# Re-timing of the LoRA mix and matmul steps in the RWKV projections, and of the last layer-0 modulation slab, within the tile plan

A Trainium2 kernel in raw Bass, reviewed for correctness before it was run.

## The reference

~~~python
import math
import jax
import jax.numpy as jnp
from jax import lax
import numpy as np
D_MODEL = 1024
BATCH = 1
SEQ = 1024
DEPTH = 2
CHUNK = 64
N_MIXERS = 2
N_ATT_LAYERS = (DEPTH + 1) // 2
N_RWKV_LAYERS = DEPTH // 2
N_VRES = max(N_RWKV_LAYERS - 1, 0)
ATT_HEAD_DIM = 64
ATT_Q_HEADS = D_MODEL // ATT_HEAD_DIM
ATT_KV_HEADS = 4
ATT_GROUP = ATT_Q_HEADS // ATT_KV_HEADS
ATT_Q_DIM = ATT_Q_HEADS * ATT_HEAD_DIM
ATT_KV_DIM = ATT_KV_HEADS * ATT_HEAD_DIM
ATT_WINDOW = 128
WINDOW_CHUNKS = ATT_WINDOW // CHUNK
ROPE_THETA = 10000.0
MAX_POS_OFFSET = 4096
NEG_INF = -1e30
RWKV_HEAD = 64
RWKV_HEADS = D_MODEL // RWKV_HEAD
DECAY_LORA = 64
AAA_LORA = 64
MV_LORA = 32
GATE_LORA = 128
GN_EPS = 64e-5
FFN_HIDDEN = ((-(-8 * D_MODEL // 3) + 255) // 256) * 256
EPS = 1e-6
kernel_name = 'hybrid_swa_sink_rwkv7_adaln'
def _rms(x, g):
    xf = x.astype(jnp.float32)
    y = xf * lax.rsqrt(jnp.mean(xf * xf, axis=-1, keepdims=True) + EPS) * g.astype(jnp.float32)
    return y.astype(x.dtype)
def _modulate(h, shift, scale):
    return h * (1.0 + scale[:, None, :]) + shift[:, None, :]
def _rope(x, cos, sin):
    half = x.shape[-1] // 2
    x1, x2 = x[..., :half], x[..., half:]
    c = cos[:, :, None, :]
    s = sin[:, :, None, :]
    return jnp.concatenate([x1 * c - x2 * s, x2 * c + x1 * s], axis=-1)
def _band(t, nc):
    parts = [jnp.pad(t, ((0, 0), (j, 0), (0, 0), (0, 0), (0, 0)))[:, :nc]
             for j in range(WINDOW_CHUNKS - 1, -1, -1)]
    return jnp.concatenate(parts, axis=2)
def _attn_mixer(h, cos, sin, w_in, w_out, q_g, k_g, sinks):
    b, s, _ = h.shape
    nc = s // CHUNK
    qkv = h @ w_in
    q, k, v = jnp.split(qkv, [ATT_Q_DIM, ATT_Q_DIM + ATT_KV_DIM], axis=-1)
    q = q.reshape(b, s, ATT_Q_HEADS, ATT_HEAD_DIM)
    k = k.reshape(b, s, ATT_KV_HEADS, ATT_HEAD_DIM)
    v = v.reshape(b, s, ATT_KV_HEADS, ATT_HEAD_DIM)
    q = _rope(_rms(q, q_g).astype(jnp.float32), cos, sin) * (ATT_HEAD_DIM ** -0.5)
    k = _rope(_rms(k, k_g).astype(jnp.float32), cos, sin)
    q = q.astype(h.dtype).reshape(b, nc, CHUNK, ATT_KV_HEADS, ATT_GROUP, ATT_HEAD_DIM)
    kb = _band(k.astype(h.dtype).reshape(b, nc, CHUNK, ATT_KV_HEADS, ATT_HEAD_DIM), nc)
    vb = _band(v.reshape(b, nc, CHUNK, ATT_KV_HEADS, ATT_HEAD_DIM), nc)
    src = jnp.arange(nc)[:, None] - jnp.arange(WINDOW_CHUNKS - 1, -1, -1)[None, :]
    valid = jnp.repeat(src >= 0, CHUNK, axis=1)
    scores = jnp.einsum('bnqhgd,bnkhd->bnhgqk', q, kb).astype(jnp.float32)
    scores = jnp.where(valid[None, :, None, None, None, :], scores, NEG_INF)
    sink = sinks.astype(jnp.float32).reshape(1, 1, ATT_KV_HEADS, ATT_GROUP, 1, 1)
    m = jnp.maximum(scores.max(axis=-1, keepdims=True), sink)
    p = jnp.exp(scores - m)
    p = p / (p.sum(axis=-1, keepdims=True) + jnp.exp(sink - m))
    o = jnp.einsum('bnhgqk,bnkhd->bnqhgd', p.astype(vb.dtype), vb).reshape(b, s, ATT_Q_DIM)
    return o @ w_out
def _wkv7_scan(r, decay, k, v, kk, a):
    b = r.shape[0]
    def step(state, inp):
        r_t, w_t, k_t, v_t, kk_t, a_t = inp
        sk = jnp.einsum('bhij,bhj->bhi', state, kk_t)
        state = (state * w_t[:, :, None, :]
                 - sk[..., None] * (kk_t * a_t)[:, :, None, :]
                 + v_t[..., None] * k_t[:, :, None, :])
        y = jnp.einsum('bhij,bhj->bhi', state, r_t)
        return state, y
    seqs = tuple(jnp.moveaxis(t, 1, 0) for t in (r, decay, k, v, kk, a))
    s0 = jnp.zeros((b, RWKV_HEADS, RWKV_HEAD, RWKV_HEAD), jnp.float32)
    _, y = lax.scan(step, s0, seqs)
    return jnp.moveaxis(y, 0, 1)
def _rwkv_mixer(h, v_first, mu, w_rkv, w0, w1, w2, a0, a1, a2, g1, g2,
                k_k, k_a, r_k, ln_w, ln_b, w_out, v0=None, v1=None, v2=None):
    b, s, d = h.shape
    f32 = jnp.float32
    xx = jnp.pad(h, ((0, 0), (1, 0), (0, 0)))[:, :-1] - h
    mix = lambda idx: h + xx * mu[idx]
    x_rkv = h[None] + xx[None] * mu[:3, None, None, :]
    r, k, v = jnp.einsum('pbsd,pde->pbse', x_rkv, w_rkv).astype(f32)
    w = -jax.nn.softplus(-(w0 + jnp.tanh(mix(3) @ w1) @ w2).astype(f32)) - 0.5
    a = jax.nn.sigmoid((a0 + (mix(4) @ a1) @ a2).astype(f32))
    g = (jax.nn.sigmoid(mix(5) @ g1) @ g2).astype(f32)
    if v0 is None:
        v_first = v
    else:
        v = v + (v_first - v) * jax.nn.sigmoid((v0 + (x_rkv[2] @ v1) @ v2).astype(f32))
    heads = lambda t: t.reshape(b, s, RWKV_HEADS, RWKV_HEAD)
    kk = heads(k * k_k.astype(f32))
    kk = kk * lax.rsqrt(jnp.maximum(jnp.sum(kk * kk, axis=-1, keepdims=True), 1e-24))
    k = k * (1.0 + (a - 1.0) * k_a.astype(f32))
    decay = jnp.exp(-jnp.exp(w))
    y = _wkv7_scan(heads(r), heads(decay), heads(k), heads(v), kk, heads(a))
    mean = jnp.mean(y, axis=-1, keepdims=True)
    var = jnp.mean(jnp.square(y - mean), axis=-1, keepdims=True)
    y = ((y - mean) * lax.rsqrt(var + GN_EPS)).reshape(b, s, d) * ln_w.astype(f32) + ln_b.astype(f32)
    bonus = jnp.sum(heads(r) * heads(k) * r_k.astype(f32), axis=-1, keepdims=True) * heads(v)
    y = (y + bonus.reshape(b, s, d)) * g
    return y.astype(h.dtype) @ w_out, v_first
def _swiglu(h, w_in, w_out):
    gate, up = jnp.split(h @ w_in, 2, axis=-1)
    return (jax.nn.silu(gate) * up) @ w_out
def setup_inputs(seed: int = 0) -> dict:
    key = jax.random.key(seed)
    ks = iter(jax.random.split(key, 48))
    nrm = lambda shape, scale: jax.random.normal(next(ks), shape, jnp.float32) * scale
    D, F = D_MODEL, FFN_HIDDEN
    NA, NB, NV = N_ATT_LAYERS, N_RWKV_LAYERS, N_VRES
    x = nrm((BATCH, SEQ, D), 1.0)
    c = nrm((BATCH, D), 1.0)
    positions = (jnp.arange(SEQ, dtype=jnp.int32)[None, :]
                 + jax.random.randint(next(ks), (BATCH, 1), 0, MAX_POS_OFFSET, dtype=jnp.int32))
    return {
        'x': x,
        'c': c,
        'positions': positions,
        'ada_w': nrm((DEPTH, D, 6 * D), 0.5 * D ** -0.5),
        'ada_b': nrm((DEPTH, 6 * D), 0.1),
        'norm1_g': 1.0 + nrm((DEPTH, D), 0.1),
        'norm2_g': 1.0 + nrm((DEPTH, D), 0.1),
        'attn_w_in': nrm((NA, D, ATT_Q_DIM + 2 * ATT_KV_DIM), D ** -0.5),
        'attn_w_out': nrm((NA, ATT_Q_DIM, D), ATT_Q_DIM ** -0.5),
        'attn_q_norm': 1.0 + nrm((NA, ATT_HEAD_DIM), 0.1),
        'attn_k_norm': 1.0 + nrm((NA, ATT_HEAD_DIM), 0.1),
        'attn_sinks': nrm((NA, ATT_Q_HEADS), 1.0),
        'rk_mu': jax.random.uniform(next(ks), (NB, 6, D), jnp.float32),
        'rk_w_rkv': nrm((NB, 3, D, D), D ** -0.5),
        'rk_w0': jax.random.uniform(next(ks), (NB, D), jnp.float32, minval=-6.0, maxval=-1.0),
        'rk_w1': nrm((NB, D, DECAY_LORA), D ** -0.5),
        'rk_w2': nrm((NB, DECAY_LORA, D), 0.5 * DECAY_LORA ** -0.5),
        'rk_a0': nrm((NB, D), 0.1),
        'rk_a1': nrm((NB, D, AAA_LORA), D ** -0.5),
        'rk_a2': nrm((NB, AAA_LORA, D), 0.5 * AAA_LORA ** -0.5),
        'rk_v0': nrm((NV, D), 0.1),
        'rk_v1': nrm((NV, D, MV_LORA), D ** -0.5),
        'rk_v2': nrm((NV, MV_LORA, D), 0.5 * MV_LORA ** -0.5),
        'rk_g1': nrm((NB, D, GATE_LORA), D ** -0.5),
        'rk_g2': nrm((NB, GATE_LORA, D), GATE_LORA ** -0.5),
        'rk_k_k': 1.0 + nrm((NB, D), 0.1),
        'rk_k_a': 1.0 + nrm((NB, D), 0.1),
        'rk_r_k': nrm((NB, RWKV_HEADS, RWKV_HEAD), 0.1),
        'rk_ln_w': 1.0 + nrm((NB, D), 0.1),
        'rk_ln_b': nrm((NB, D), 0.01),
        'rk_w_out': nrm((NB, D, D), D ** -0.5),
        'ffn_w_in': nrm((DEPTH, D, 2 * F), D ** -0.5),
        'ffn_w_out': nrm((DEPTH, F, D), F ** -0.5),
    }
def reference(x, c, positions, ada_w, ada_b, norm1_g, norm2_g,
              attn_w_in, attn_w_out, attn_q_norm, attn_k_norm, attn_sinks,
              rk_mu, rk_w_rkv, rk_w0, rk_w1, rk_w2, rk_a0, rk_a1, rk_a2,
              rk_v0, rk_v1, rk_v2, rk_g1, rk_g2, rk_k_k, rk_k_a, rk_r_k,
              rk_ln_w, rk_ln_b, rk_w_out, ffn_w_in, ffn_w_out):
    inv_freq = ROPE_THETA ** (-jnp.arange(0, ATT_HEAD_DIM, 2, dtype=jnp.float32) / ATT_HEAD_DIM)
    ang = positions.astype(jnp.float32)[..., None] * inv_freq
    cos, sin = jnp.cos(ang), jnp.sin(ang)
    c_act = jax.nn.silu(c)
    v_first = None
    for i in range(DEPTH):
        mod = c_act @ ada_w[i] + ada_b[i]
        sh1, sc1, gt1, sh2, sc2, gt2 = jnp.split(mod, 6, axis=-1)
        h = _modulate(_rms(x, norm1_g[i]), sh1, sc1)
        j = i // N_MIXERS
        if i % N_MIXERS == 0:
            y = _attn_mixer(h, cos, sin, attn_w_in[j], attn_w_out[j],
                            attn_q_norm[j], attn_k_norm[j], attn_sinks[j])
        elif j == 0:
            y, v_first = _rwkv_mixer(h, v_first, rk_mu[j], rk_w_rkv[j], rk_w0[j], rk_w1[j], rk_w2[j],
                                     rk_a0[j], rk_a1[j], rk_a2[j], rk_g1[j], rk_g2[j],
                                     rk_k_k[j], rk_k_a[j], rk_r_k[j], rk_ln_w[j], rk_ln_b[j], rk_w_out[j])
        else:
            y, v_first = _rwkv_mixer(h, v_first, rk_mu[j], rk_w_rkv[j], rk_w0[j], rk_w1[j], rk_w2[j],
                                     rk_a0[j], rk_a1[j], rk_a2[j], rk_g1[j], rk_g2[j],
                                     rk_k_k[j], rk_k_a[j], rk_r_k[j], rk_ln_w[j], rk_ln_b[j], rk_w_out[j],
                                     rk_v0[j - 1], rk_v1[j - 1], rk_v2[j - 1])
        x = x + gt1[:, None, :] * y
        h = _modulate(_rms(x, norm2_g[i]), sh2, sc2)
        x = x + gt2[:, None, :] * _swiglu(h, ffn_w_in[i], ffn_w_out[i])
    return x
_drawn_inputs = setup_inputs
def setup_inputs(seed=0):
    import zlib
    import numpy as np
    out = dict(_drawn_inputs(seed))
    spreads = {}
    factors = {'attn_q_norm': 8.0,
     'attn_k_norm': 8.0,
     'attn_sinks': 8.0,
     'rk_w1': 6.696,
     'rk_w2': 7.556,
     'rk_a0': 7.789,
     'rk_ln_w': 3.381,
     'rk_ln_b': 40.963}
    for name, (base, spread) in spreads.items():
        noise = np.random.default_rng([zlib.crc32(name.encode()), seed]).standard_normal(out[name].shape)
        drawn = base * np.exp(spread * noise) if base else spread * noise
        out[name] = jnp.asarray(drawn.astype(out[name].dtype))
    for name, factor in factors.items():
        out[name] = (out[name] * factor).astype(out[name].dtype)
    return out
~~~

## The kernel before

This version passed the check below.

Parts that the change does not touch are left out, as marked.

~~~python
import itertools
import math
from contextlib import ExitStack
import numpy as np
import concourse.bass as bass
from concourse import mybir
F32 = mybir.dt.float32
F32R = mybir.dt.float32r
I32 = mybir.dt.int32
ALU = mybir.AluOpType
ACT = mybir.ActivationFunctionType
AX = mybir.AxisListType
P = 128
D = 1024
S = 1024
KC = D // P
HALF = 512
NH = S // HALF
DEPTH = 2
HEAD = 64
QCH = 8
KCH = 2
GROUP = 4
VDIM = 256
CHUNK = 64
NT = S // P
FH = 2816
FSTEP = 256
FITER = FH // FSTEP
FS = FSTEP // P
PAIRS = KC
LEVELS = [1, 2, 4, 8, 16, 32]
EPS = 1e-6
GN_EPS = 64e-5
NEG = -1e30
TWO_PI = 2.0 * math.pi
PI_A = 6.28125
PI_B = float(np.float32(0.0019350051879882812))
PI_C = float(np.float32(TWO_PI - PI_A - PI_B))
ROUND = 12582912.0
ANG_MAX = 3.1415925
LN_EXP = "natural_log_exp_and_others"
V_ADAB = 0
V_GAIN = V_ADAB + DEPTH * 6 * KC
V_MU = V_GAIN + 2 * DEPTH * KC
V_W0 = V_MU + 6 * KC
V_A0 = V_W0 + KC
V_KK = V_A0 + KC
V_KA = V_KK + KC
V_RK = V_KA + KC
V_LNW = V_RK + KC
V_LNB = V_LNW + KC
V_QKG = V_LNB + KC
V_C = V_QKG + QCH + KCH
V_SINK = V_C + KC
V_END = V_SINK + 16
C_IDENT = 0
C_ONES = C_IDENT + P
C_BLOCK = C_ONES + P
C_ROT = C_BLOCK + P
C_IDST = C_ROT + P
C_STRICT = C_IDST + CHUNK
C_CAUSAL = C_STRICT + CHUNK
C_FIRST = C_CAUSAL + CHUNK
C_LEVEL = C_FIRST + P
C_FREQ = C_LEVEL + len(LEVELS) * CHUNK
C_EPS = C_FREQ + 1
C_GNEPS = C_EPS + 1
C_END = C_GNEPS + 1
C_RESET = C_END
C_ALL = C_RESET + HALF
SIGNALS = """
# ... lines 73 to 99 left out
def build_program(nc, t):
    ctx = ExitStack()
    with ctx:
        stage = [0]
        def sb(name, shape, dt=F32, c=ctx):
            stage[0] += 1
            return c.enter_context(nc.sbuf_tensor(f"{name}_{stage[0]}", shape, dt))
# ... lines 107 to 113 left out
        for line in SIGNALS.split():
            names, _, unit = line.partition("*")
            made.append(Sig(ctx.enter_context(nc.semaphore(names.replace("/", "_or_"))), int(unit or 1)))
# ... lines 117 to 128 left out
        ps = ctx.enter_context(nc.psum_tensor("ps", [P, 8, HALF], F32))
# ... lines 130 to 134 left out
        tables = sig("tables", 16)
        def product(pe, out, w_hi, w_lo, x_hi, x_lo, kc=KC, first=True, last=True):
            for k in range(kc):
                pe.matmul(out, w_hi(k), x_hi(k), start=first and k == 0, stop=False)
                pe.matmul(out, w_hi(k), x_lo(k), start=False, stop=False)
                ins = pe.matmul(out, w_lo(k), x_hi(k), start=False, stop=last and k == kc - 1)
            return ins
        class Plan:
            RELEASE = {"out": "x_done", "down": "x_done", "gate": "silu_done", "up": "act_mul",
                       "qk": "raw_done", "v": "v_out", "ada": "mod_done", "rkv": "taken"}
            def __init__(self, banks):
                self.order, self.tiles, self.slots = [], [], []
# ... lines 147 to 160 left out
            def tile(self, kind, h, idx, use, cuts=()):
                signal = self.RELEASE[kind]
                n = self.counted(signal)
                if signal == "x_done":
                    self.x_count[h, idx] = n
                if kind == "ada":
                    self.mod_at[idx] = n
                self.turn += 1
                bank = self.banks[self.turn % len(self.banks)]
                g = len(self.tiles)
                self.tiles.append((kind, h, idx, use, bank, self.use_bank(bank, signal, n), n))
                for s in use:
                    self.slots[s][2] = g
                if kind in ("qk", "v", "out", "gate", "up"):
                    self.reader[h] = g + 1
                elif kind == "rkv":
                    self.reader[(3 * h + idx[0]) % 2] = g + 1
                elif kind == "down":
                    self.down_end = g + 1
                start, self.open = 0, True
                for stop in (*cuts, KC):
                    self.order.append(("part", g, start, stop))
                    if stop < KC:
                        self.between()
                    start = stop
                self.open, late, self.late = False, self.late, []
                self.add(*late)
                return g
            def add(self, *steps):
                for step in steps:
                    if self.late or step[0] == "slab" and self.open:
                        self.late.append(step)
                    elif step[0] == "slab":
                        self.tile("ada", 0, step[1], [])
                    else:
                        self.order.append(step)
            def between(self):
                if self.side:
                    self.add(*self.side.pop(0))
            def flush(self):
                while self.side:
                    self.between()
            def norm_steps(self, n, h, bank):
                i = len(self.norms)
                x = [self.x_count.get((h, k), 0) for k in range(KC)]
                self.norms.append((n, h, bank, self.use_bank(bank, "nln_done", i + 1), x, self.reader.get(h, 0)))
                head = [("square", i, 0)]
                for k in range(KC - 1):
                    head += [("square", i, k + 1), ("add", i, k)]
                return head + [("add", i, KC - 1)], [("root", i)], [("apply", i, k) for k in range(KC + 1)]
            def ada_steps(self, *slabs):
                out = []
                for i, slab in enumerate(slabs):
                    for k in range(KC):
                        out.append(("piece", self.pieces, slab, k))
                        self.pieces += 1
                        if k == KC // 2 - 1 and i:
                            out.append(("slab", slabs[i - 1]))
                return out + [("slab", slabs[-1])]
        def at_gaps(places, *lists):
            groups = [[] for _ in range(1 + max(max(at) for at in places))]
            for at, steps in zip(places, lists):
                for gap, group in zip(at, steps):
                    groups[gap] += group
            return groups
        def spread(steps, n):
            return [list(steps[i:i + n]) for i in range(0, len(steps), n)]
        def joined(*lists):
            return [sum(x, []) for x in itertools.zip_longest(*lists, fillvalue=[])]
        def ffn_tiles(plan, layer, h):
            def up(i, f, what):
                index = (layer * FITER * FS + i * FS + f) * 2 + (what == "up")
                plan.tile(what, h, i * FS + f, [plan.slot("ffn_w_in", index)])
                plan.between()
            for i in range(FITER + 1):
                if i < FITER:
                    up(i, 0, "gate")
                if i:
                    wide = [plan.slot("ffn_w_out", layer * FITER * FS + (i - 1) * FS + f) for f in range(FS)]
                    for d in range(KC):
                        plan.tile("down", h, d, wide)
                        if d % 4 == 3:
                            plan.between()
                if i < FITER:
                    up(i, 0, "up")
                    for f in range(1, FS):
                        up(i, f, "gate"), up(i, f, "up")
        def tail_plan(plan, layer, w_out, banks, norm_banks, ada=(), ada_later=()):
            n = 2 * layer + 1
            if layer:
                plan.add(*[("zsplit", 0, k) for k in range(KC)])
                plan.side = spread([("zsplit", 1, k) for k in range(KC)], 2) + [[("zback", 1)]]
            for h in range(NH):
                for d in range(KC):
                    plan.tile("out", h, d, [plan.slot(w_out, d)], cuts=(2, 4, 6) if plan.side and not h and not layer else ())
                    if layer and not h and not d:
                        plan.add(("zback", 0))
                    plan.between()
                plan.flush()
                if h == 0:
                    plan.banks = banks
                    head, root, rest = plan.norm_steps(n, 0, norm_banks[0])
                    plan.side = joined(spread(head, 8) + [root] + spread(rest, 2), [[], [], []] + spread(list(ada), 2))
            head, root, rest = plan.norm_steps(n, 1, norm_banks[1])
            plan.side = spread(head, 4) + [root] + spread(rest, 2) + spread(list(ada_later), 1)
            plan.ffn_norm = len(plan.norms) - NH
            for h in range(NH):
                ffn_tiles(plan, layer, h)
                plan.flush()
                if layer == 0 and h == 0:
                    head, root, rest = plan.norm_steps(2, 0, norm_banks[0])
                    makes, lows = mix_steps(plan, 0, [0])
                    plan.side = spread(head, 4) + [root] + spread(rest, 2)
                    plan.side += [[("lload", 0), ("edge", 0)], [("lload", 1)], [("lsplit", 0)], [("lsplit", 1)]]
                    plan.side += joined(makes, [[]] + lows)
            return plan
        def mix_steps(plan, h, mixes):
            makes, lows = [], []
            for k in range(KC):
                makes.append([])
                lows.append([])
                for n, mix in enumerate(mixes):
                    q = len(plan.mixes)
                    plan.mix_at[h, mix, k] = q
                    plan.mixes.append((h, mix, k, n == 0, plan.reader[(3 * h + mix) % 2] if mix < 3 else 0))
                    makes[-1].append(("mix", q))
                    lows[-1].append(("low", q))
            return makes, lows
        def projection_tiles(plan, norm_bank):
            gaps = 3 * KC
            plan.banks = [0, 1, 2, 4]
            spill = []
            for h in range(NH):
                for p in range(3):
                    n = 3 * h + p
                    plan.lora_bank.append(plan.use_bank(3, "lora1_act", n + 1))
                    for j in range(KC):
                        m = KC * n + j
                        plan.lora2_bank.append(plan.use_bank(5 + m % 2, "taken_lora", m + 1))
                    first = [("lora1", n, k) for k in range(KC)]
                    second = [[("lora2", n, j)] for j in range(KC)]
                    more, last = [], None
                    if p < 2:
                        makes, lows = mix_steps(plan, h, [p + 1, 3 + p])
                        at = [2 * k for k in range(KC)]
                        pairs = [a + b for a, b in zip(makes, lows)]
                        more.append((at, pairs))
                    else:
                        makes, lows = mix_steps(plan, h, [3 + p])
                        at = list(range(KC))
                        more += [(at, makes), ([k + 1 for k in at], lows)]
                    lag = at[-1] + 4
                    more += [([k + 3 for k in at], [[x] for x in first]), ([lag], [[("lact", n)]]),
                             ([lag + 2 + j for j in range(KC)], second)]
                    if n:
                        more += [([4], [[("lload", 2 * n + 1)]]), ([8], [[("lsplit", 2 * n + 1)]])]
                    if n < 5:
                        more += [([lag], [[("lload", 2 * n + 2)]]), ([max(lag + 4, gaps - 2)], [[("lsplit", 2 * n + 2)]])]
                    if n == 0:
                        head, root, rest = plan.norm_steps(2, 1, norm_bank)
                        more += [([2 + k for k in range(KC)], spread(head, 2)), ([16], [root])]
                    if n == 2:
                        makes, lows = mix_steps(plan, 1, [0])
                        at = [12 + 3 * k // 2 for k in range(KC)]
                        more += [([8], [[("edge", 1)]]), ([8 + k for k in range(5)], spread(rest, 2)), (at, makes),
                                 ([k + 1 for k in at], lows)]
                    own = at_gaps([x[0] for x in more], *[x[1] for x in more])
                    plan.side = joined(spill, own)
                    for j in range(KC):
                        plan.tile("rkv", h, (p, j), [plan.slot("w_rkv", p * KC + j)], cuts=(3, 6))
                        plan.between()
                    if n < 5:
                        spill, plan.side = plan.side, []
                    else:
                        plan.flush()
            return plan
        def attention_steps(plan, h):
            nu = NT
            for u in range(nu * h, nu * (h + 1)):
                plan.units.append(([plan.use_bank(4 + 2 * (u % 2) + s, "o_lo", u + 1) for s in range(2)], plan.reader[h]))
            last = nu * (h + 1)
            steps = [[("scores", nu * h)], [("scores", nu * h + 1)], [("weigh", nu * h), ("turn", nu * h)]]
            for u in range(nu * h, last):
                steps.append([("values", u)])
                if u + 1 < last:
                    steps.append([("weigh", u + 1)])
                if u + 2 < last:
                    steps[-1].append(("scores", u + 2))
                if u + 1 < last:
                    steps.append([("turn", u + 1)])
            return steps + [[("reload", h)]]
        def layer0_plan():
            plan = Plan([0, 1])
            plan.add(("cond",), ("rope",))
            norms = [plan.norm_steps(0, h, 6 + h) for h in range(NH)]
            plan.add(*norms[0][0], ("trig",), *norms[0][1])
            plan.add(*plan.ada_steps(1, 0), *norms[0][2])
            def aux():
                i = len(plan.aux)
                plan.aux.append((plan.use_bank(2, "q_rt", i + 1), plan.use_bank(3, "m2_done", i + 1)))
                return [("aux", i)]
            for h in range(NH):
                if h:
                    plan.side = attention_steps(plan, 0)
                else:
                    head, root, rest = norms[1]
                    plan.side = joined(spread(head, 6) + [root] + spread(rest, 2), spread(plan.ada_steps(2, 4, 3), 3))
                for n in range(QCH + KCH):
                    j = (QCH + n) % (QCH + KCH)
                    if n and plan.side:
                        plan.side[0] = aux() + plan.side[0]
                    elif n:
                        plan.side = [aux()]
                    plan.tile("qk", h, j, [plan.slot("wqk", j)], cuts=(3, 6) if h else (4,))
                    if h:
                        plan.between()
                use = [plan.slot("wv", i) for i in range(2)]
                plan.tile("v", h, 0, use)
                plan.add(*aux())
                plan.tile("v", h, 1, use)
                plan.flush()
                plan.add(("shift", h))
            plan.banks = [0, 1, 2]
            plan.side = attention_steps(plan, 1)
            ada = plan.ada_steps(5)
            tail_plan(plan, 0, "attn_w_out", [0, 1, 2, 4, 5, 6], (3, 7), ada, plan.ada_steps(*range(6, 12)))
            return projection_tiles(plan, 7)
        def layer_block(layer, plan, gate, first_slot=None):
            NW, AHEAD = 4, 2
            front = layer == 0
            NU = NH * NT
            HG = 2 * GROUP
            tiles, slots = plan.tiles, plan.slots
            top = []
            for kind, h, idx, use, bank, before, n in tiles:
                top.append(max([*use, top[-1] if top else 0]))
            half = [slice(h * HALF, (h + 1) * HALF) for h in range(NH)]
            gate2 = (6 * layer + 5) * KC
            with ExitStack() as c:
                hi, lo = sb("hi", [P, KC, S], F32R, c), sb("lo", [P, KC, S], F32R, c)
                ready = 1 if first_slot else 0
                with ExitStack() as landing:
                    wr = [sb(f"w{s}", [P, KC, P], c=landing) for s in range(ready, NW)]
                wl = [sb(f"wl{s}", [P, KC, P], F32R, c) for s in range(ready, NW)]
                wh = [sb(f"wh{s}", [P, KC, P], F32R, c) for s in range(ready, NW)]
                if ready:
                    wr, wl, wh = [first_slot[0], *wr], [first_slot[1], *wl], [first_slot[2], *wh]
                sq = [sb(f"sq{b}", [P, HALF], c=c) for b in range(2)]
                total = [sb(f"squares{h}", [P, HALF], c=c) for h in range(NH)]
                tn = [sb(f"t{b}", [P, HALF], c=c) for b in range(2)]
                if front:
                    cact, lf = sb("cact", [P, KC], c=c), sb("lora", [P, HALF], c=c)
                    with ExitStack() as pieces_at:
                        acc = [sb(f"ada_acc{b}", [P, D], c=pieces_at) for b in range(2)]
                        piece = [sb(f"piece{b}", [P, D], c=pieces_at) for b in range(4)]
                    with ExitStack() as landing:
                        xb = [sb(f"xx{b}", [P, HALF], c=landing) for b in range(2)]
                        sb("lora_at", [P, D], c=landing)
                        lr = [sb(f"lora_w{b}", [P, KC, P], c=landing) for b in range(2)]
                    sb("xx_at", [P, D], c=c)
                    lh, ll = sb("lora_hi", [P, HALF], F32R, c), sb("lora_lo", [P, HALF], F32R, c)
                    lwl = [sb(f"lora_wl{b}", [P, KC, P], F32R, c) for b in range(2)]
                    lwh = [sb(f"lora_wh{b}", [P, KC, P], F32R, c) for b in range(2)]
                with ExitStack() as c2:
                    if front:
                        cos, sin = sb("cos", [P, S], c=c2), sb("sin", [P, S], c=c2)
                        kb, vt = sb("keys", [P, KCH, S], c=c2), sb("vt", [P, NT, VDIM], c=c2)
                        vsh = piece[0][:, :].rearrange("p (a n) -> p a n", n=VDIM)
                        pb = [piece[1 + a][:, :].rearrange("p (s j n) -> p s j n", s=2, j=GROUP) for a in range(2)]
                        pt = [piece[3][:, b * HALF:(b + 1) * HALF].rearrange("p (j n) -> p j n", j=GROUP) for b in range(2)]
                        qraw = [sb(f"qk_raw{b}", [P, HALF], c=c2) for b in range(2)]
                        qsq, qrt, qm = (sb(x, [P, HALF], c=c2) for x in ("qk_sq", "qk_rt", "qk_m2"))
                        mx, nm, es, den = (sb(x, [P, 2, HG], c=c2) for x in ("mx", "nm", "es", "den"))
                        pos = kb[:, 0, :].bitcast(I32)
                        ang, turns, red = kb[:, 1, :], vt[:, 0:4, :].rearrange("p a n -> p (a n)"), vt[:, 4:8, :].rearrange("p a n -> p (a n)")
                with ExitStack() as c3:
                    ah, al = sb("act_hi", [P, FS, HALF], F32R, c3), sb("act_lo", [P, FS, HALF], F32R, c3)
                    sg = [sb(f"silu{b}", [P, HALF], c=c3) for b in range(2)]
                    af = [sb(f"act{b}", [P, HALF], c=c3) for b in range(2)]
                    hp = sb("h_prev", [P, KC, HALF + 1], c=c3) if front else None
                signals = {n: sig(n) for n in (
                    "whi wlo tile_done x_done silu_done act_mul act_hi act_done square_done add_done nms_done nln_done root_done "
                    "t_done n_hi n_lo mod_done mod_vec raw_done q_rt m2_done v_out o_lo taken taken_lora lora1_act").split()}
                whi, wlo, tile_done, x_done, silu_done, act_mul, act_hi, act_done, square_done, add_done, nms_done, nln_done, \
                    root_done, t_done, n_hi, n_lo, mod_done, mod_vec, raw_done, q_rt, m2_done, v_out, o_lo, taken, taken_lora, lora1_act = signals.values()
                w_in = [sig(f"w_in{s}", 16) for s in range(NW)]
                end, x_kept, z_hi, z_lo = sig("stored", 16), sig("x_kept", 16), sig("z_hi"), sig("z_lo")
                z_back = [sig(f"z_back{h}", 16) for h in range(NH)]
                cact_done, x_in, x_back, pos_in = sig("cact_done"), [sig(f"x_in{h}", 16) for h in range(NH)], [sig(f"x_back{h}", 16) for h in range(NH)], sig("pos_in", 16)
                piece_in, piece_done = [sig(f"piece_in{b}", 16) for b in range(4)], sig("piece_done")
                ang_step, red_done, trig_done = sig("ang_step"), sig("red_done"), sig("trig_done")
                aux_done, qln_done, m1_done, q_sum, q_out = sig("aux_done"), sig("qln_done"), sig("m1_done"), sig("q_sum"), sig("q_out")
                v_shifted, zeroed = [sig(f"v_shifted{h}", 16) for h in range(NH)], sig("v_zeroed")
                sc_done, masked, mx_step, nm_done = sig("sc_done"), sig("sc_masked"), sig("mx_step"), sig("nm_done")
                exp_done, den_step, p_done, o_hi = sig("exp_done"), sig("den_step"), sig("p_done"), sig("o_hi")
                tp_done, pt_out, pv_done = [[sig(f"{x}{b}") for b in range(2)] for x in ("tp_done", "pt_out", "pv_done")]
                edge_done, xx_done, mix_f, mix_hi, mix_lo = sig("edge_done"), sig("xx_done"), sig("mix_f"), sig("mix_hi"), sig("mix_lo")
                lora_k, lora1_hi, lora1_lo, lora2_done = sig("lora_k"), sig("lora1_hi"), sig("lora1_lo"), sig("lora2_done")
                lora_w_in, lora_w_hi, lora_w_lo = [sig(f"lora_w_in{b}", 16) for b in range(2)], sig("lora_w_hi"), sig("lora_w_lo")
                kept, kept_lora = [sig(f"kept{b}", 16) for b in range(2)], [sig(f"kept_lora{b}", 16) for b in range(2)]
                def scratch_of(a, h, j):
                    return t["scratch"][a, h * 8:(h + 1) * 8, :, j, :].rearrange("c p n -> p c n")
                def mixed(x, lora, h, mix, k):
                    return lora[:, k % 2, :] if mix >= 3 else x[:, k, half[(3 * h + mix) % 2]]
                def freed(before):
                    return signals[before[0]].at(before[1])
                def pair_bank(u, s):
                    return ps[:, 4 + 2 * (u % 2) + s, :].rearrange("p (j n) -> p j n", j=GROUP)
                def both_banks(u):
                    b = 4 + 2 * (u % 2)
                    return ps[:, b:b + 2, :].rearrange("p s (j n) -> p (s j) n", j=GROUP)
                def token_tile(u):
                    return slice((u // 2) * P, (u // 2 + 1) * P)
                def group_heads(u):
                    return slice((u % 2) * GROUP, (u % 2 + 1) * GROUP)
                with nc.Block() as block:
                    @block.sync
                    def _(sp):
                        loaded = [ready]
                        def load(upto):
                            while loaded[0] < min(upto + 1, len(slots)):
                                n = loaded[0]
                                name, index, last = slots[n]
                                if n >= NW:
                                    sp.wait_ge(*tile_done.at(slots[n - NW][2] + 1))
                                settle(sp)
                                sp.dma_start(wr[n % NW][:, :, :], t[name][index]).then_inc(*w_in[n % NW].up)
                                loaded[0] += 1
                        pieces = [(e[2], e[3]) for e in plan.order if e[0] == "piece"]
                        begun = [0]
                        def load_pieces(upto):
                            while begun[0] < min(upto + 1, len(pieces)):
                                n = begun[0]
                                slab, k = pieces[n]
                                sp.wait_ge(*piece_done.at(max(n - 3, 0)))
                                if slab == 5:
                                    sp.wait_ge(*o_lo.at(NU))
                                settle(sp)
                                sp.dma_start(piece[n % 4][:, :], t["ada_w"][slab, :, k, :]).then_inc(*piece_in[n % 4].up)
                                begun[0] += 1
                        def keep(i):
                            n, j = divmod(i, KC)
                            sp.wait_ge(*taken.at(i + 1))
                            settle(sp)
                            sp.dma_start(scratch_of(n % 3, n // 3, j), sg[i % 2][:, :].rearrange("p (c n) -> p c n", n=CHUNK)).then_inc(*kept[i % 2].up)
                        def keep_lora(i):
                            n, j = divmod(i, KC)
                            sp.wait_ge(*taken_lora.at(i + 1))
                            settle(sp)
                            sp.dma_start(scratch_of(3 + n % 3, n // 3, j), af[i % 2][:, :].rearrange("p (c n) -> p c n", n=CHUNK)).then_inc(*kept_lora[i % 2].up)
                        if front:
                            sp.dma_start(vec[:, :], t["vecs"]).then_inc(*tables.up)
                            sp.dma_start(con[:, :], t["consts"][:, 0:C_END]).then_inc(*tables.up)
                            sp.dma_start(pos, t["positions"]).then_inc(*pos_in.up)
                            sp.dma_start(xt[:, :, half[0]], t["xT"][:, :, half[0]]).then_inc(*x_in[0].up)
                        for step, *e in plan.order:
                            if step == "part" and e[1] == 0:
                                load(top[e[0]] + AHEAD + 1)
                            elif step == "piece":
                                load_pieces(e[0] + (3 if e[1] != 3 else min(3, KC - 1 - e[2])))
                                if e[0] == 13:
# ... lines 522 to 524 left out
                            elif step == "shift":
# ... lines 526 to 531 left out
                                sp.dma_start(vsh[CHUNK:P, :, :], vt[0:CHUNK, 4 * h:4 * h + 4, :]).then_inc(*v_shifted[h].up)
                                first = 1 if h == 0 else 0
                                sp.dma_start(vsh[0:CHUNK, first:4, :], vt[CHUNK:P, 4 * h + first - 1:4 * h + 3, :]).then_inc(*v_shifted[h].up)
                            elif step == "reload":
                                h, = e
# ... lines 537 to 620 left out
                    def _(act):
# ... lines 622 to 643 left out
                        for step, *e in plan.order:
# ... lines 645 to 677 left out
                            elif step == "lsplit":
                                n, = e
                                act.wait_ge(*lora_w_in[n % 2].at(n // 2 + 1))
                                act.activation(lwh[n % 2][:, :, :], lr[n % 2][:, :, :], ACT.Copy).then_inc(*lora_w_hi.up)
                            elif step == "lact":
                                n, = e
                                act.wait_ge(*lora_k.at(KC * (n + 1)))
# ... lines 685 to 747 left out
                    def _(pe):
                        def chunks(x, k0, k1):
                            return lambda k: x[:, k0 + k, :]
                        def gemm(g, start, stop):
# ... lines 752 to 758 left out
                            if kind == "down":
                                if idx == 0:
                                    pe.wait_ge(*act_done.at(((n - 1 - NH * KC) // KC + 1) * FS))
                                for f, s in enumerate(use):
                                    ins = product(pe, out, lambda k: wh[s % NW][:, idx, :], lambda k: wl[s % NW][:, idx, :],
                                                  lambda k: ah[:, f, :], lambda k: al[:, f, :], kc=1, first=f == 0, last=f == FS - 1)
                            elif kind == "ada":
                                pe.wait_ge(*piece_done.at(n * KC))
                                for j in range(KC):
                                    ins = pe.matmul(out[:, j:j + 1], acc[(n - 1) % 2][:, j * P:(j + 1) * P], con[:, C_ONES:C_ONES + 1], start=True, stop=True)
                            elif kind == "v":
                                for q in range(2):
                                    tok = slice(h * HALF + (2 * idx + q) * P, h * HALF + (2 * idx + q + 1) * P)
                                    for i, s in enumerate(use):
# ... lines 773 to 775 left out
                                        ins = product(pe, out[:, q * VDIM:(q + 1) * VDIM], lambda k: hi[:, 4 * i + k, tok], lambda k: lo[:, 4 * i + k, tok],
                                                      lambda k: w_hi[:, k, :], lambda k: w_lo[:, k, :], kc=4, first=i == 0, last=i == 1)
                            else:
                                s, x = use[0] % NW, half[(3 * h + idx[0]) % 2] if kind == "rkv" else half[h]
                                for k in range(start, stop):
# ... lines 781 to 790 left out
                                    ins = product(pe, out, lambda _: wh[s][:, k, :], lambda _: wl[s][:, k, :],
                                                  lambda _: hi[:, k, x], lambda _: lo[:, k, x], kc=1, first=k == 0, last=k == KC - 1)
                            if stop == KC:
                                ins.then_inc(*tile_done.up)
# ... lines 795 to 838 left out
                        for step, *e in plan.order:
# ... lines 840 to 850 left out
                            elif step == "lora1":
# ... lines 852 to 856 left out
                                product(pe, ps[:, 3, :], lambda _: lwh[0][:, k, :], lambda _: lwl[0][:, k, :], lambda _: ah[:, k % 2, :],
                                        lambda _: al[:, k % 2, :], kc=1, first=k == 0, last=k == KC - 1).then_inc(*lora_k.up)
                            elif step == "lora2":
                                n, j = e
# ... lines 861 to 876 left out
                    def _(dve):
                        def evict(g):
# ... lines 879 to 896 left out
                            elif kind == "v":
                                dve.wait_ge(*tile_done.at(g + 1))
                                dve.tensor_copy(vt[:, 4 * h + 2 * idx:4 * h + 2 * idx + 2, :],
                                                ps[:, bank, :].rearrange("p (q n) -> p q n", q=2)).then_inc(*v_out.up)
                            elif kind == "ada":
                                dve.wait_ge(*tile_done.at(g + 1))
                                cols = slice(idx * KC, (idx + 1) * KC)
# ... lines 904 to 985 left out
                        for step, *e in plan.order:
# ... lines 987 to 1045 left out
                            elif step == "low":
# ... lines 1047 to 1049 left out
                                dve.tensor_tensor(mixed(lo, al, h, mix, k), tn[q % 2][:, :], mixed(hi, ah, h, mix, k).bitcast(F32),
                                                  ALU.subtract).then_inc(*mix_lo.up)
                            elif step == "lact":
                                n, = e
                                dve.wait_ge(*lora1_act.at(n + 1))
# ... lines 1055 to 1095 left out
        def wkv_phase(first_slot):
# ... lines 1097 to 1099 left out
            NC = S // CHUNK
            W8 = [P, PAIRS, CHUNK]
            RING, NL, QP = 3, 2, PAIRS // 2
            BLK = CHUNK // 2 ** NL
            DP, DIAG = 2 * CHUNK // BLK * PAIRS, BLK + 1
            DSIZE = 2 * BLK * DIAG
            n_img, t_img = t["n_blocks"], t["t_blocks"]
            with ExitStack() as c:
# ... lines 1108 to 1131 left out
                DEC = math.exp(-0.5)
# ... lines 1133 to 1659 left out
        with ExitStack() as c:
            first_slot = sb("w0", [P, KC, P], c=c), sb("wl0", [P, KC, P], F32R, c), sb("wh0", [P, KC, P], F32R, c)
            wkv_phase(first_slot)
            plan = Plan([0, 1, 2, 4, 5, 6])
            layer_block(1, tail_plan(plan, 1, "rk_w_out", plan.banks, (3, 7)), (6 + 2) * KC, first_slot)
def constants():
    con = np.zeros((P, C_ALL), np.float32)
# ... lines 1667 to 1690 left out
def layout(x, c, positions, ada_w, ada_b, norm1_g, norm2_g,
           attn_w_in, attn_w_out, attn_q_norm, attn_k_norm, attn_sinks,
           rk_mu, rk_w_rkv, rk_w0, rk_w1, rk_w2, rk_a0, rk_a1, rk_a2,
           rk_v0, rk_v1, rk_v2, rk_g1, rk_g2, rk_k_k, rk_k_a, rk_r_k,
# ... lines 1695 to 1704 left out
    wk, wv = w_in[:, D:D + VDIM], w_in[:, D + VDIM:]
    w_out = np.asarray(attn_w_out[0]).reshape(16, HEAD, D)[order].reshape(D, D)
    vecs = np.concatenate(
        [cols(ada_b), np.concatenate([cols(g[l]) for l in range(DEPTH) for g in (norm1_g, norm2_g)], 1),
         cols(rk_mu[0]), cols(rk_w0[0]), cols(rk_a0[0]), cols(rk_k_k[0]), cols(rk_k_a[0]), cols(rk_r_k[0]),
         cols(rk_ln_w[0]), cols(rk_ln_b[0])]
        + [cols(np.tile(attn_q_norm[0], 2))] * QCH + [cols(np.tile(attn_k_norm[0], 2))] * KCH
# ... lines 1712 to 1719 left out
    arrays = {
# ... lines 1721 to 1726 left out
        "wv": wv.reshape(2, 4, P, VDIM).transpose(0, 2, 1, 3).reshape(2, P, KC, P),
        "attn_w_out": tiles(w_out),
        "w_rkv": np.concatenate([tiles(np.asarray(rk_w_rkv[0][p])) for p in range(3)]),
        "lora1": np.concatenate([tiles(m) for m in lora1]),
# ... lines 1731 to 1736 left out
def kernel(**inputs):
# ... lines 1738 to 1741 left out
    t = {k: nc.dram_tensor(f"in_{k}", a.shape, mybir.dt.from_np(a.dtype), kind="ExternalInput").ap()
         for k, a in arrays.items()}
    t["outT"] = nc.dram_tensor("outT", (P, KC, S), F32, kind="ExternalOutput").ap()
    t["scratch"] = nc.dram_tensor("scratch", (6, S // CHUNK, P, KC, CHUNK), F32, kind="Internal").ap()
    t["n_blocks"] = nc.dram_tensor("n_blocks", (2, 2 * PAIRS * HEAD * (CHUNK + 1)), F32, kind="Internal").ap()
    t["t_blocks"] = nc.dram_tensor("t_blocks", (2, 2, 2 * PAIRS * HEAD * (CHUNK + 1)), F32, kind="Internal").ap()
    t["x_kept"] = nc.dram_tensor("x_kept", (P, KC, S), F32, kind="Internal").ap()
# ... lines 1749 to 1753 left out
~~~

## The change

The plan hides small jobs in the gaps between large matmul tiles. The change moves each first-stage LoRA matmul further behind the mix that feeds it, except for h = 1, p = 2. It also spreads the first half's gate mixes over every second gap, so the tensor engine does not stall on them. The matmul of modulation slab 5 is taken off the end of the attention output tiles and put at the head of the later modulation work, which runs between the FFN tiles.

~~~diff
--- before.py
+++ after.py
@@ -301,17 +301,17 @@
                     second = [[("lora2", n, j)] for j in range(KC)]
                     more, last = [], None
                     if p < 2:
                         makes, lows = mix_steps(plan, h, [p + 1, 3 + p])
-                        at = [2 * k for k in range(KC)]
+                        at, behind = [2 * k for k in range(KC)], 4
                         pairs = [a + b for a, b in zip(makes, lows)]
                         more.append((at, pairs))
                     else:
                         makes, lows = mix_steps(plan, h, [3 + p])
-                        at = list(range(KC))
+                        at, behind = [(1 if h else 2) * k for k in range(KC)], 3 if h else 4
                         more += [(at, makes), ([k + 1 for k in at], lows)]
-                    lag = at[-1] + 4
-                    more += [([k + 3 for k in at], [[x] for x in first]), ([lag], [[("lact", n)]]),
+                    lag = at[-1] + behind + 1
+                    more += [([k + behind for k in at], [[x] for x in first]), ([lag], [[("lact", n)]]),
                              ([lag + 2 + j for j in range(KC)], second)]
                     if n:
                         more += [([4], [[("lload", 2 * n + 1)]]), ([8], [[("lsplit", 2 * n + 1)]])]
                     if n < 5:
@@ -381,10 +381,10 @@
                 plan.flush()
                 plan.add(("shift", h))
             plan.banks = [0, 1, 2]
             plan.side = attention_steps(plan, 1)
-            ada = plan.ada_steps(5)
-            tail_plan(plan, 0, "attn_w_out", [0, 1, 2, 4, 5, 6], (3, 7), ada, plan.ada_steps(*range(6, 12)))
+            *ada, last = plan.ada_steps(5)
+            tail_plan(plan, 0, "attn_w_out", [0, 1, 2, 4, 5, 6], (3, 7), ada, [last, *plan.ada_steps(*range(6, 12))])
             return projection_tiles(plan, 7)
         def layer_block(layer, plan, gate, first_slot=None):
             NW, AHEAD = 4, 2
             front = layer == 0
~~~

## The check

The check is the build for the chip, then a run in the instruction-level simulator with its race detector on. The run must end, and the outputs must be finite and agree with the reference within bounds. The ways it can end:

A. it passes
B. a data race: two accesses to the same memory (SBUF, PSUM or DRAM) that nothing orders, a PSUM bank conflict among them
C. a semaphore race: a wait that different increments can meet, or an increment or clear that is not ordered with a wait and can change what the wait sees
D. deadlock or hang: instructions wait on each other for ever, whether the build finds the cycle, the simulator stops, or the run times out
E. NaN or inf turns up in an output or on the way
F. wrong values: finite, but they differ from the reference by more than the check allows
G. a read of memory that was never written or still holds another tile's data, or an access out of bounds
H. the build refuses the kernel: no space, an operand or instruction that the hardware rules do not allow, or a check of the builder such as low-precision accumulation
I. the chip stops the program with an error

## The review, before the run

**Slab 5 against its consumer (first in time).** Slab 5 of layer 0 is the FFN gate: `gate2 = (6 * layer + 5) * KC`. Every `down` tile releases its bank through `x_done`, so each one is evicted into x with that gate.

Before the change, `ada_steps(5)` was 8 pieces plus the slab, or five groups of two after three empty groups. The slab therefore ran in gap 8 of the second half's eight `out` tiles, ahead of any FFN tile.

Now it heads `ada_later`, behind `spread(head, 4) + [root] + spread(rest, 2)`:
- `head` has 16 steps, which is 4 groups.
- `root` is 1 group.
- `rest` has 9 steps, which is 5 groups.

Slab 5 is therefore the 11th group.

The gaps of `ffn_tiles` for h = 0 count as follows:
- i = 0 gives gaps 1 to 4.
- At i = 1 the gate tile gives gap 5.
- The eight `down` tiles give gaps 6 and 7.
- The remaining three tiles give gaps 8 to 10.
- The gate tile of i = 2 gives gap 11.

All eight `down` tiles of i = 1 thus precede slab 5 in `plan.order`.

The vector engine evicts the `ada` tile (`cols = slice(idx * KC, ...)`), and by the structure of `evict` the `down` tiles too, both in plan order. The down eviction needs the sixth `mod_done` (slab order 1, 0, 2, 4, 3, 5), and `mod_at` exists to supply that count. The vector queue would then wait on an increment it issues itself, 12 tiles later. The tensor engine cannot run ahead to help, because six banks rotate and the down tiles are never released. If the hidden wait is absent, the gate columns are read unwritten.

**Mix numbering at n = 2.** Mix numbers `q` are handed out by `mix_steps` call order. `low` shows that `tn[q % 2]` is the working buffer.

For h = 0, p = 2, mix 5 takes Q..Q+7, now at gaps 0, 2, ..., 14, with lows one gap later. The next call takes Q+8..Q+15 for half 1. It is still placed at `12 + 3 * k // 2`, which is 12, 13, 15, and so on.

The two sequences used to be disjoint (0–7, then from 12). They now overlap:
- Gap 12 holds mix Q+6 and then mix Q+8. Both have the same parity, and low Q+6 comes only at gap 13.
- Mix Q+7 comes at gap 14, after Q+8 and Q+9.

Counted waits by `q` assume ascending order. Reusing `tn` for Q+8 needs low Q+6, which is later in the same vector queue. This is a second self-wait; without the wait, the buffer is overwritten early.

**Checked and sound.**
- Piece numbering is unchanged, because `ada_steps(5)` is still called before `ada_steps(6..11)`.
- Accumulators still alternate: slab 5 is the sixth ada tile and reads `acc[1]`. Slab 6 uses `acc[0]`, and slab 5 precedes all of slab 6's pieces.
- `ada_later` has 55 groups. With the 10 norm groups that is 65, within the 66 FFN gaps.
- For p < 2, `lag` is 19 and `lora2` reaches gap 28 of 24. Five groups spill into the next projection, as four did before.
- `lora1` at `at + behind` trails its low, and the two-slot `k % 2` LoRA operand still alternates. For p < 2 each `lora1` comes right with the mix two later, so this spot depends on hidden waits.
- For h = 1, p = 2 the spacing is exactly as before.
- Shapes, dtypes, allocations and arithmetic are untouched.

**Least trusted place:** the first group of `ada_later` against the eight `down` tiles of i = 1. After it comes the overlap of mix 5 with the half-1 mixes.

Chances: A 4%, B 3%, C 2%, D 79%, E 5%, F 2%, G 4%, H 1%, I 0%.

Forecast: D

## The result

The version deadlocked.

~~~text
DeadlockException: Deadlock detected!
simulate(): machine quiescent with 29 timeline(s) still parked — deadlock:
  core 0 I-12533: parked on SemWait { wait: SyncWait { sync_type: semaphore, id: 223, ant_name: Some("mod_done"), wait_mode: sem_ge_imm, wait_value: Some(7), wait_reg: None }, receive_overhead_ns: 11 }
  core 0 I-1765: parked on SemWait { wait: SyncWait { sync_type: semaphore, id: 207, ant_name: Some("whi"), wait_mode: sem_ge_imm, wait_value: Some(51), wait_reg: None }, receive_overhead_ns: 35 }
  core 0 I-1767: parked on DeviceAcquire { device: Engine { engine: Pool, component: WAIT_STAGE }, role: OTHER, parts: DeviceParts { mask: 65535, mode: 0 } }
  core 0 I-1769: parked on DeviceAcquire { device: Engine { engine: Pool, component: WAIT_STAGE }, role: OTHER, parts: DeviceParts { mask: 65535, mode: 0 } }
  core 0 I-1771: parked on DeviceAcquire { device: Engine { engine: Pool, component: WAIT_STAGE }, role: OTHER, parts: DeviceParts { mask: 65535, mode: 0 } }
  core 0 I-1773: parked on DeviceAcquire { device: Engine { engine: Pool, component: WAIT_STAGE }, role: OTHER, parts: DeviceParts { mask: 65535, mode: 0 } }
  core 0 I-1775: parked on DeviceAcquire { device: Engine { engine: Pool, component: WAIT_STAGE }, role: OTHER, parts: DeviceParts { mask: 65535, mode: 0 } }
  core 0 I-1777: parked on DeviceAcquire { device: Engine { engine: Pool, component: WAIT_STAGE }, role: OTHER, parts: DeviceParts { mask: 65535, mode: 0 } }
  core 0 I-1779: parked on DeviceAcquire { device: Engine { engine: Pool, component: WAIT_STAGE }, role: OTHER, parts: DeviceParts { mask: 65535, mode: 0 } }
  core 0 I-1781: parked on DeviceAcquire { device: Engine { engine: Pool, component: WAIT_STAGE }, role: OTHER, parts: DeviceParts { mask: 65535, mode: 0 } }
  core 0 I-1789: parked on DeviceAcquire { device: Engine { engine: Pool, component: ISSUE_QUEUE }, role: OTHER, parts: DeviceParts { mask: 65535, mode: 0 } }
  core 0 I-2911: parked on SemWait { wait: SyncWait { sync_type: semaphore, id: 220, ant_name: Some("t_done"), wait_mode: sem_ge_imm, wait_value: Some(26), wait_reg: None }, receive_overhead_ns: 4 }
  core 0 I-543: parked on SemWait { wait: SyncWait { sync_type: semaphore, id: 209, ant_name: Some("tile_done"), wait_mode: sem_ge_imm, wait_value: Some(59), wait_reg: None }, receive_overhead_ns: 0 }
  core 0 I-6312: parked on DeviceAcquire { device: Engine { engine: PE, component: WAIT_STAGE }, role: OTHER, parts: DeviceParts { mask: 65535, mode: 0 } }
  core 0 I-6312: parked on SemWait 
~~~

## The repair

A later version passed the same check. Against the failing version:

~~~diff
--- before.py
+++ after.py
@@ -256,19 +256,19 @@
                     if layer and not h and not d:
                         plan.add(("zback", 0))
                     plan.between()
                 plan.flush()
                 if h == 0:
                     plan.banks = banks
                     head, root, rest = plan.norm_steps(n, 0, norm_banks[0])
                     plan.side = joined(spread(head, 8) + [root] + spread(rest, 2), [[], [], []] + spread(list(ada), 2))
             head, root, rest = plan.norm_steps(n, 1, norm_banks[1])
-            plan.side = spread(head, 4) + [root] + spread(rest, 2) + spread(list(ada_later), 1)
+            plan.side = spread(list(ada_later[:1]), 1) + spread(head, 4) + [root] + spread(rest, 2) + spread(list(ada_later[1:]), 1)
             plan.ffn_norm = len(plan.norms) - NH
             for h in range(NH):
                 ffn_tiles(plan, layer, h)
                 plan.flush()
                 if layer == 0 and h == 0:
                     head, root, rest = plan.norm_steps(2, 0, norm_banks[0])
                     makes, lows = mix_steps(plan, 0, [0])
                     plan.side = spread(head, 4) + [root] + spread(rest, 2)
                     plan.side += [[("lload", 0), ("edge", 0)], [("lload", 1)], [("lsplit", 0)], [("lsplit", 1)]]
@@ -301,19 +301,19 @@
                     second = [[("lora2", n, j)] for j in range(KC)]
                     more, last = [], None
                     if p < 2:
                         makes, lows = mix_steps(plan, h, [p + 1, 3 + p])
                         at, behind = [2 * k for k in range(KC)], 4
                         pairs = [a + b for a, b in zip(makes, lows)]
                         more.append((at, pairs))
                     else:
                         makes, lows = mix_steps(plan, h, [3 + p])
-                        at, behind = [(1 if h else 2) * k for k in range(KC)], 3 if h else 4
+                        at, behind = list(range(KC)), 3
                         more += [(at, makes), ([k + 1 for k in at], lows)]
                     lag = at[-1] + behind + 1
                     more += [([k + behind for k in at], [[x] for x in first]), ([lag], [[("lact", n)]]),
                              ([lag + 2 + j for j in range(KC)], second)]
                     if n:
                         more += [([4], [[("lload", 2 * n + 1)]]), ([8], [[("lsplit", 2 * n + 1)]])]
                     if n < 5:
                         more += [([lag], [[("lload", 2 * n + 2)]]), ([max(lag + 4, gaps - 2)], [[("lsplit", 2 * n + 2)]])]
                     if n == 0:
~~~

## Which parts matter

Each of these was run through the same check:

- only the part of the repair at lines 265 to 265 (from `plan.side = spread(head, 4) + [root] + spread(rest, 2) + spread(list(a`) of the failing version: deadlocked, as before
- only the part of the repair at lines 310 to 310 (from `at, behind = [(1 if h else 2) * k for k in range(KC)], 3 if h else 4`) of the failing version: deadlocked, as before

## Why

Two independent orderings in the plan each deadlock. The printed run stops at the first one.

**First fault: slab 5 behind the down tiles.** The cause is `*ada, last = plan.ada_steps(5)` together with `[last, *plan.ada_steps(*range(6, 12))]`. In `tail_plan` the moved step queues behind `spread(head, 4) + [root] + spread(rest, 2)`, which is 4 + 1 + 5 = 10 groups. Slab 5 therefore runs at the 11th gap.

`ffn_tiles` uses gaps 1 to 4 at i = 0. Gap 5 follows the gate tile of i = 1, and the eight `down` tiles come next. Counting tiles from 1:
- 5 ada, 24 qk and v, and 16 out tiles make 45.
- Tiles 46–49 are i = 0, and tile 50 is the gate tile.
- Tiles 51–58 are the `down` tiles.
- Tile 63 is slab 5.

In code order the waiter comes first: the vector engine's eviction of tile 51. It needs the gate from slab 5 (`gate2 = (6 * layer + 5) * KC`). The holder is the eviction of tile 63, which is later in the same vector queue. So the vector engine waits on its own later increment. The tensor engine cannot pass tile 57, because tile 57 needs the bank of tile 51 back out of six.

The four semaphore waits printed in full fit if every count reads one above the plan's own:

| Signal | Parked at | Plan count | Meaning |
|---|---|---|---|
| `mod_done` | 7 | 6 | slab 5, in order 1, 0, 2, 4, 3, 5 |
| `tile_done` | 59 | 58 | last `down` tile, which frees the buffer for the 50th weight load |
| `whi` | 51 | 50 | that same load |
| `t_done` | 26 | 25 | first apply of the fourth norm, planned after the fourth `down` tile |

Read without the offset, tile 58 would already be done and two `down` tiles evicted, which does not fit this fault. Where the offset comes from is not visible. Instruction I-12533 is placed on the vector engine by emission order only.

**Second fault: mixes out of number order.** In the projection with h = 0 and p = 2, `at` became 0, 2, ..., 14, with lows one gap later. The half-1 mixes get the next numbers but keep `12 + 3 * k // 2`, so they start at gap 12.

Call the first number Q. Gap 12 then holds mix Q+6 and mix Q+8, while low Q+6 is at gap 13 and mix Q+7 at gap 14. Mix Q+8 and low Q+6 share `tn[q % 2]`. In code order mix Q+8 comes first and low Q+6 later. The code of the mix step is left out; if it runs on the vector engine and waits for that buffer, the vector engine again waits on itself.

**The repair.**
- `spread(list(ada_later[:1]), 1)` at the front puts slab 5 in gap 1, before any `down` tile. For layer 1 `ada_later` is empty and nothing changes.
- `list(range(KC)), 3` restores mixes at gaps 0–7 and lows at 1–8, clear of gap 12.

Both are cures: each puts the producer before its consumer, and no wait is removed. The part runs decide that both are needed, since each alone still deadlocks. The longer `behind` of 4 for p < 2 stays in the passing version and is not at fault.

**Not settled.** The exact wait of the second deadlock is not shown. That line also moved `lora1`, `lact`, `lora2` and the LoRA weight steps. Projections with p < 2 keep the same `lag` of 19 and pass, so the wider spacing of mix 5 is the best candidate.

## On a chip

Yes, a chip would hang too: the waits are real semaphores, and the Trainium skill's PSUM page says VectorE's queue is strictly first-in first-out, so a wait on a later increment of the same queue is never met. The Trainium skill's "Debugging Trainium Hangs" lists unsatisfiable semaphore waits as a cause of kernel hangs. No run on a chip is shown.

## The review in hindsight

The forecast was right. The step that decided it was counting gaps: ten norm groups ahead of slab 5, then "All eight `down` tiles of i = 1 thus precede slab 5 in `plan.order`". That was joined to `gate2` and to the vector engine evicting both kinds of tile in one order. The tool's parked counts agree with it once an offset of one is allowed.

The review also named the overlap of mix 5 with the half-1 mixes as a second self-wait. On this the part runs show only that, with slab 5 repaired alone, the kernel still deadlocks.

There were two small gaps. The review expected a wait for the sixth `mod_done` while the tool prints 7. An offset of one explains this, and the code that would show it is left out. For the mixes it gave a buffer wait that no printed line contains, and it covered itself with "without the wait, the buffer is overwritten early". Its caution about `lora1` beside the mix two later for p < 2 proved harmless, since the repaired version keeps that timing and passes.

## What to carry to other kernels

When a step moves in a static schedule that several engines walk in order, find the first consumer of its result and count positions up to both. If producer and consumer run on one in-order engine, a consumer that is placed first and waits on that producer waits for ever.

When numbered steps are spread wider, check that they still end before the next numbered run begins, because buffers chosen by number assume ascending order. If a change makes two such moves, check each one alone: here repairing either one alone left the kernel deadlocked.
